# A change to a kernel

A Trainium2 kernel in raw Bass. Each change is traced through the code before it is run; then its result is given, and at the end why.

## The inputs

From the reference program:

~~~python
D_MODEL = 1024
BATCH = 1
SEQ = 1024
DEPTH = 1
N_MIXERS = 2
N_HYENA_LAYERS = (DEPTH + N_MIXERS - 1) // N_MIXERS
N_NA_LAYERS = DEPTH // N_MIXERS
GRID_W = 64
RMS_EPS = 1e-6
HY_SHORT_CONV = 3
HY_EMB_DIM = 33
HY_N_BANDS = (HY_EMB_DIM - 1) // 2
HY_FILTER_WIDTH = 64
HY_FAST_DECAY_PCT = 0.3
HY_SLOW_DECAY_PCT = 1.5
HY_DECAY_TARGET = 1e-2
NA_HEADS = 16
NA_HEAD_DIM = D_MODEL // NA_HEADS
NA_KH = 8
NA_KW = 16
FFN_HIDDEN = -(-8 * D_MODEL // (3 * 256)) * 256
CTX_LEN = 256
GLA_HEADS = 4
GLA_DK = 128
GLA_DV = 256
GLA_KW = GLA_HEADS * GLA_DK
GLA_VW = GLA_HEADS * GLA_DV
GATE_RANK = 16
GATE_NORM = 16.0
CHUNK = 64
ROPE_BASE = 10000.0
POOL_WINDOWS = (2, 4, 8, 16)
POOL_GROUPS = 4
POOL_W = D_MODEL
POOL_GW = POOL_W // POOL_GROUPS
EPS = 1e-6
IN_SPLITS = (GLA_KW, GLA_KW, GLA_VW, GLA_VW, GATE_RANK, GATE_RANK, POOL_W, POOL_W, D_MODEL, D_MODEL)
D_IN = 2 * GLA_KW + 2 * GLA_VW + 2 * GATE_RANK + 2 * POOL_W + 2 * D_MODEL
_drawn_inputs = setup_inputs
def setup_inputs(seed=0):
    out = dict(first_inputs(seed))
    for name, value in second_inputs(seed + 1).items():
        if name != "x":
            out[name + "_2"] = value
    return out
def setup_inputs(seed=0):
    import zlib
    import numpy as np
    out = dict(_drawn_inputs(seed))
    spreads = {}
    factors = {'norm_mix': 2.866,
     'norm_ffn': 10.955,
     'norm_final': 7.892,
     'hy_b_in': 3.208,
     'hy_conv_b': 3.071,
     'hy_f_b1': 8.0,
     'hy_f_b2': 8.0,
     'hy_f_b3': 8.0,
     'hy_f_freq': 8.0,
     'hy_decay': 3.054,
     'b_mod_2': 4.713,
     'hy_b_out': 8.0,
     'ctx_2': 3.375,
     'gla_norm_g_2': 5.334,
     'pool_scale_2': 5.01}
    for name, (base, spread) in spreads.items():
        noise = np.random.default_rng([zlib.crc32(name.encode()), seed]).standard_normal(out[name].shape)
        drawn = base * np.exp(spread * noise) if base else spread * noise
        out[name] = __import__('jax').numpy.asarray(drawn.astype(out[name].dtype))
    for name, factor in factors.items():
        out[name] = (out[name] * factor).astype(out[name].dtype)
    return out
~~~

## The kernel

This version passes the check below. Parts that the changes do not touch are left out, as marked.

~~~python
from contextlib import ExitStack
import numpy as np
import concourse.bass as bass
from concourse import mybir
F32 = mybir.dt.float32
F32R = mybir.dt.float32r
ACT = mybir.ActivationFunctionType
ALU = mybir.AluOpType
ds = bass.ds
P = 128
D = 1024
T = 1024
KT = D // P
TC = 256
# ... lines 15 to 21 stand in the diff
NCH = T // CH
NCC = TC // CH
GATE_NORM = 16.0
CLAMP = 40.0 * GATE_NORM
# ... lines 26 to 29 left out
PAD = 8
# ... lines 31 to 57 left out
def inv_rows(e):
    return max(o for o, j in enumerate(INV) if j[0] == "rows" and j[1] <= 128 * e < j[1] + j[2])
PAIRS = N2 // 2
# ... lines 61 to 67 left out
def sfwd_aux(*job):
    return len([j for j in SFWD[:SFWD.index(job)] if j[0] != "panel"]) + 1
# ... lines 70 to 77 left out
def ztap_aux(*job):
    return len([j for j in ZTAP[:ZTAP.index(job)] if j[0] != "panel"]) + 1
PHASES = [("mlp0", 1, 0), ("zin0", 1, 1), ("zin1", 1, 1), ("norm1", 1, 0), ("zin2", 1, 1), ("mlp1", 1, 0),
          ("zin3", 1, 1), ("mlp2", 1, 0), ("ztap", len(ZTAP), len(ZPANELS)), ("sfwd", len(SFWD), X0_SFWD),
          ("spec", 0, 0), ("inv", len(INV), 0), ("wout", 8, 8), ("first", 1, 1), ("norm2", 1, 0), ("second", 3, 3)]
for _f in range(2, S_END + 1):
# ... lines 84 to 92 stand in the diff
    if _f % 2 == 0:
        RING += [("d", _f - 2, _i) for _i in range(4)]
def item(kind, j, i=0):
    return RING.index((kind, j, i))
Q_JUMP = item("f", S_END - 1)
# ... lines 98 to 101 left out
for _j in range(0, S_END, 2):
# ... lines 103 to 105 left out
PHASES += [("norm3s", 1, 0), ("lrx", 1, 0), ("norm3", 1, 0), ("lr", 1, 1), ("heads", HJ * HEADS, HP * HEADS), ("mixa", 8, 8),
# ... lines 107 to 110 left out
TS = T // 2
J0, N0, A0 = {}, {}, {}
_j = _n_ = 0
for _name, _jobs, _pan in PHASES:
# ... lines 115 to 120 left out
RING_PANELS = N0[f"f{S_END}"] - N0[f"f{S_FIRST}"]
assert N0[f"f{S_FIRST}"] % 2 == 0 and QSLOT[-1] == 3
assert N0["wout"] % 2 == 0
assert V_PANEL % 2 == 0 and HP % 2 == 0
_a = 0
AUX = {"norm1": 1, "mlp0": 1, "mlp1": 1, "mlp2": 1, "ztap": 2 * N2, "sfwd": len(SFWD) - X0_SFWD, "inv": len(INV), "norm2": 1,
       "norm3s": 1, "normc": 1, "lrx": 1, "heads": HA * HEADS, "pool": 8, "norm4": 1, "norm5": 1}
# ... lines 128 to 136 left out
    def wait(self, but=0):
        self.eng.wait_ge(self.sem, self.base + (self.n - but))
    def link(self, ins):
        self.do(ins)
        self.wait()
# ... lines 142 to 146 left out
def program(nc, d, out):
    ctx = ExitStack()
    with ctx:
# ... lines 150 to 152 left out
        def sem(name):
            return ctx.enter_context(nc.semaphore(name))
# ... lines 155 to 161 left out
        RA = RH + 65536
        RX = RA + 65536
        RT = RX + 32768
        assert o_small + 568 <= o_raw and RT + 18880 <= nc.sbuf_usable_end
        K = 1024
# ... lines 167 to 179 left out
        H = at("H", [P, 2, KT, T], RH, F32R)
# ... lines 181 to 190 left out
        crep = at("crep", [P, 2 * D], RA + 56 * K)
# ... lines 192 to 194 left out
        Hf = H[:, :, :, :].bitcast(F32)
        T2h = at("T2h", [P, 2, 4, TS], RA, F32R)
        T2t = at("T2t", [P, 2, 4, TS], RA)
        T3h = at("T3h", [P, 2, 4, TS], RA + 32 * K, F32R)
        T3t = at("T3t", [P, 2, 4, TS], RA + 32 * K)
        T4h = [at("T4hi", [P, 4, TS], RA + 24 * K, F32R), at("T4lo", [P, 4, TS], RA + 56 * K, F32R)]
        T4t = at("T4t", [P, 4, TS], RA + 56 * K)
        S1w, S2w = (at(f"S{x + 1}w", [P, 4, P], RT + 4 * K + 2 * K * x) for x in range(2))
# ... lines 203 to 212 left out
        S = at("S", [P, KT, T], RA)
# ... lines 214 to 231 left out
        CX = at("CX", [P, KT, TC], RA + 56 * K)
        cxacc = at("cxacc", [P, TC], RA + 31 * K)
# ... lines 234 to 254 left out
        OE, SZA, SGA = [KD[0], KD[1]], BB, ROT
        SS = [at("SF", [P, DV], RT + 16 * K), at("SB", [P, DV], RT + 17 * K)]
# ... lines 257 to 259 left out
        W_U = T + 2 * PAD
# ... lines 261 to 283 left out
        panel_done, aux_done = sem("panel_done"), sem("aux_done")
        evac = [sem(f"evac{s}") for s in range(4)]
        act_chain, dve_chain = sem("act_chain"), sem("dve_chain")
# ... lines 287 to 310 left out
        class NormSems:
            def __init__(self, tag, chain=True, split=True, tiles=True):
# ... lines 313 to 317 left out
                if split:
                    self.hi, self.lo = sem(f"hi_{tag}"), sem(f"lo_{tag}")
        n1, n2 = NormSems("mix", tiles=False), NormSems("ffn", tiles=False)
        n3, ncx, n4 = NormSems("x2"), NormSems("ctx"), NormSems("fin2", split=False)
# ... lines 322 to 328 left out
        silu_c = sem("silu_c")
        mod_in = [sem(f"mod_in{m}") for m in range(2)]
        crep_in = vec_in
        mod_used = sem("mod_used")
# ... lines 333 to 349 left out
        skip_made, y_made, y_hi, y_lo = sem("skip_made"), sem("y_made"), sem("y_hi"), sem("y_lo")
        xr_in = sem("xr_in")
        gx_hi, gx_lo, gx0 = n2.hi, n2.lo, KT
# ... lines 353 to 355 left out
        sg_made, ff_prod, ff_hi, ff_lo = (sem(x) for x in ("sg_made", "ff_prod", "ff_hi", "ff_lo"))
        q_hi, q_lo, q_done, q_sum = (arg_made, 3), (tabs_made, N2), (decay_made, N2), (hb_made, 1)
        v1_made, u_made, d_out = (tap_sum, N2), (c_made, 24), (s_made, KT)
        t_sum, t_hi, t_lo = (skip_made, KT), (y_made, KT), (sn_made, PAIRS)
        t1_sum, t1_lo = (y_hi, KT), (y_lo, KT)
        gate_part, silu_part = (n1.sq, KT), (n1.acc, KT + 2)
# ... lines 362 to 367 stand in the diff
            kind, j, i = RING[m]
            if kind == "d":
                return quarter(wraw, i)
            return {0: quarter(wraw, 0), 2: quarter(wraw, 3), 5: quarter(wraw, 1)}[i]
        def panel_of(kind, j):
            return N0[f"{kind}{j}"]
        def raw_landed(n):
            return raw_in[n % 2], 16 * (n // 2 + 1)
        def d_done(j, o):
            if ("d", j, 0) in RING:
                return past(q_done, item("d", j, o // 2) + 1) if o % 2 else past(d_out, D_OUTS[j] + o // 2 + 1)
# ... lines 379 to 381 left out
        def a_tile(f):
            return 4 + f % 2 if f < S_END else f - S_END
        def gate_panel(f):
            return ("first", 0) if f == 0 else ("second", 1) if f == 1 else (f"f{f}", 0)
        def up_panel(f):
            return ("second", 0) if f == 0 else ("second", 2) if f == 1 else (f"f{f}", 1)
        x_spilled, rot_in, cx_in = sem("x_spilled"), sem("rot_in"), sem("cx_in")
# ... lines 389 to 424 left out
        def heads_pe(pe, h, free, panel_mm, first=False):
# ... lines 426 to 585 left out
        def heads_act(act, h, ch, first=False, last=False):
# ... lines 587 to 616 left out
            act.wait_ge(hi_made if first else split_made, h * HP + V_PANEL)
# ... lines 618 to 661 left out
            for e in range(2):
                act.wait_ge(panel_done, h * HP + (N0["heads"] + 5 + e))
                A_(SZA[e][:, :], p(21 + e)[:, :], ACT.Silu).then_inc(evac[slot("heads", 21 + e)], 1)
# ... lines 665 to 697 left out
        def heads_dve(dve, h, ch, first=False, last=False):
# ... lines 699 to 836 left out
            if last:
                for q in range(2):
# ... lines 839 to 841 left out
                    V_.tensor_tensor(A[:, 1, O_ORDER[q], :], TT[q][:, :], A[:, 0, O_ORDER[q], :].bitcast(F32),
                                     ALU.subtract).then_inc(za_lo, 1)
# ... lines 844 to 858 left out
        def _(sp):
# ... lines 860 to 867 left out
            for k in range(2):
                sp.dma_start(X[:, k, :], xv[:, k, :]).then_inc((cx_in, x_in[0])[k], 16)
# ... lines 870 to 882 left out
            def modp(f):
                if f >= 2:
                    sp.wait_ge(mod_used, f - 1)
                sp.dma_start((mw if f < 16 else TT[2:4])[f % 2][:, :], d["modp"][f, :, :]).then_inc(mod_in[f % 2], 16)
            def conditions(crep=crep):
                sp.dma_start(crep[:, :], d["cvec"].to_broadcast([P, 2 * D])).then_inc(crep_in, 16)
            panels(2, 4)
            sp.wait_ge(n1.lo, KT)
# ... lines 891 to 941 left out
            for m in range(N2):
# ... lines 943 to 949 left out
                if m == 11:
# ... lines 951 to 956 left out
                    sp.wait_ge(split_made, N0["wout"])
# ... lines 958 to 967 left out
            sp.wait_ge(panel_done, N0["wout"])
# ... lines 969 to 975 left out
            n = N0["wout"]
# ... lines 977 to 979 left out
            panel(n + 1, (n + 1) % 2)
            sp.wait_ge(ended["pe"], 1)
            sp.wait_ge(ended["act"], 1)
# ... lines 983 to 992 stand in the diff
                for m in fs:
                    if m + 2 < 16:
                        loads.setdefault(N0[f"f{f}"] + 3 + (m - fs[0]) // 2, []).append(m + 2)
            def ff_panel(n):
                name = [x for x, _, k in PHASES if k and N0[x] <= n][-1]
                q = n - N0[name]
                if name == "down2":
# ... lines 1000 to 1007 left out
                    f = int(name[1:])
                    panel(n, n % 2, down_rows[f // 8] - 2 * FPARTS[f // 8] + 2 * (f % 8) + q)
            def split_panels(lo, hi):
# ... lines 1011 to 1025 stand in the diff
            for f in range(S_FIRST, S_END):
                n = N0[f"f{f}"] + 2
                ring_panel(n + 1, "f", f, 2)
                ring_panel(n, "f", f, 5)
                if f % 2 == 0:
# ... lines 1031 to 1038 stand in the diff
            n = N0["lr"]
            for q in range(2):
                sp.wait_ge(split_made, n + q - 1)
                panel(n + q, (n + q) % 2)
# ... lines 1043 to 1102 left out
        def _(pool):
# ... lines 1104 to 1109 left out
            def pair(i, quick=False):
                for s in range(2):
# ... lines 1112 to 1117 left out
                    nc.gpsimd.tensor_tensor(wlo[:, s, :, :], wraw[:, s, :, :], whi[:, s, :, :].bitcast(F32),
                                            ALU.subtract).then_inc(split_made, 1)
            def rest(pairs_lo, pairs_hi):
                with pool.Fori(pairs_lo, pairs_hi) as i:
                    pair(i)
            rest(1, N0["wout"] // 2)
# ... lines 1124 to 1133 left out
            sub, add = ALU.subtract, ALU.add
            tt = nc.gpsimd.tensor_tensor
            def split(n):
                s = n % 2
                pool.wait_ge(*raw_landed(n))
                pool.wait_ge(panel_done, n - 1)
                nc.gpsimd.tensor_copy(whi[:, s, :, :], wraw[:, s, :, :]).then_inc(hi_made, 1)
                pool.wait_ge(hi_made, n + 1)
                tt(wlo[:, s, :, :], wraw[:, s, :, :], whi[:, s, :, :].bitcast(F32), sub).then_inc(split_made, 1)
            n_sum = 0
            def sum_(out, a, b, op):
                nonlocal n_sum
                tt(out, a, b, op).then_inc(t_sum[0], 1)
                n_sum += 1
                return n_sum
            def summed(n):
                pool.wait_ge(*past(t_sum, n))
            def moving_sums(k):
                sum_(T3t[:, 1, k, :], Hf[:, 0, k, TS:T], Hf[:, 1, k, TS:T], add)
                n = sum_(T3t[:, 0, k, :], Hf[:, 0, k + 4, TS:T], Hf[:, 1, k + 4, TS:T], add)
# ... lines 1154 to 1161 stand in the diff
                summed(n)
                return sum_(T4t[:, k, :], T4t[:, k, :], T2t[:, 1, k, :], sub)
# ... lines 1164 to 1170 stand in the diff
                n = sum_(Ht[:, 1, k, TS:T], Hf[:, 0, k, TS:T], Hf[:, 1, k, TS:T], add)
                summed(n)
                n = sum_(Ht[:, 0, k, TS:T], Hf[:, 0, k, 0:TS], Hf[:, 1, k, 0:TS], add)
                summed(n)
                return sum_(Ht[:, 1, k, TS:T], Ht[:, 1, k, TS:T], Ht[:, 0, k, TS:T], sub)
            def first_low(k):
                pool.wait_ge(*past(t_hi, 12 + k + 1))
                tt(H[:, 1, k, TS:T], Ht[:, 1, k, TS:T], Hf[:, 0, k, TS:T], sub).then_inc(t_lo[0], 1)
            def weight_sums(f):
                n, q = panel_of("f", f), 4 * (f - S_FIRST)
                pool.wait_ge(*raw_landed(n + 1))
                if f > S_FIRST:
                    pool.wait_ge(*past(q_lo, item("f", f - 1, 6) + 1))
                tt(S1w[:, :, :], quarter(wraw, 2), quarter(wraw, 3), add).then_inc(q_sum[0], 1)
                pool.wait_ge(*raw_landed(n))
                pool.wait_ge(*past(q_sum, q + 1))
                tt(S2w[:, :, :], S1w[:, :, :], quarter(wraw, 0), sub).then_inc(q_sum[0], 1)
                tt(S3w[:, :, :], quarter(wraw, 0), quarter(wraw, 2), sub).then_inc(q_sum[0], 1)
            def low(m, src):
# ... lines 1190 to 1200 stand in the diff
                low(m + 3, S1w[:, :, :])
                pool.wait_ge(*past(q_sum, q + 3))
                low(m + 4, S3w[:, :, :])
                low(m + 5, raw_quarter(m + 5))
# ... lines 1205 to 1237 stand in the diff
                if f % 2 == 0:
                    m = item("d", f - 2)
                    for i in range(4):
                        low(m + i, raw_quarter(m + i))
            pool.sem_inc(hi_made, RING_PANELS)
            pool.sem_inc(split_made, RING_PANELS)
            n = N0[f"f{S_END}"]
            pool.wait_ge(*past(q_done, item("f", S_END - 1, 3) + 1))
            for k in range(4):
                pool.dma_start(H[:, :, k, TS:T], b12[:, :, k, :]).then_inc(b12_back[0], 16)
            for u in range(2):
                pool.wait_ge(*raw_landed(n + u))
# ... lines 1250 to 1253 left out
            rest(N0[f"d{S_END - 2}"] // 2, N0["lr"] // 2)
            split(N0["lr"])
            pool.wait_ge(n3.acc, KT + 1)
            split(N0["heads"])
            n = N0["heads"] + 1
            pool.wait_ge(*raw_landed(n))
# ... lines 1260 to 1263 left out
            split(n + 1)
# ... lines 1265 to 1267 left out
            rest(V_PANEL // 2 + HEADS * HP // 2, NSPLIT // 2)
# ... lines 1269 to 1277 left out
        def _(pe):
# ... lines 1279 to 1283 left out
            def panel_mm(p, ws, act, width, nk, ready=None, order=range(KT), part=range(KT), pair=(whi, wlo)):
                last = None
                step = min(512, width)
                for q, k in enumerate(order[:nk]):
                    if q not in part:
                        continue
                    if ready is not None:
                        pe.wait_ge(ready[0], ready[1] + q + 1)
# ... lines 1292 to 1297 left out
            def panel_jobs(phase, trips, act, nk=8, ready=None, per=4, order=range(KT)):
                n0 = N0[phase]
                with pe.Fori(0, trips) as i:
                    for u in range(per):
                        pe.wait_ge(split_made, i * per + (n0 + u + 1))
                        free(phase, u, i, per)
                        panel_mm(ps[slot(phase, u)], (n0 + u) % 2, act, T, nk, ready, order).then_inc(panel_done, 1)
# ... lines 1305 to 1325 left out
            def mlp(phase, u, w, src, ready):
                free(phase, u)
                pe.wait_ge(*ready)
# ... lines 1329 to 1521 left out
            def hidden(f):
                ph = f"f{f}"
                for u in range(2):
                    n = N0[ph] + u
                    pe.wait_ge(split_made, n + 1)
                    free(ph, u)
                    p = ps[slot(ph, u)]
                    if f == S_END and u == 0:
                        for c, ks in ((0, range(KT)), (1, (4, 5, 6, 7, 0, 1, 2, 3))):
                            for q, k in enumerate(ks):
                                if c and k == 0:
                                    pe.wait_ge(*past(b12_back, 64))
                                for w, a in ((whi, 0), (whi, 1), (wlo, 0)):
                                    last = mm(p[:, c * TS:(c + 1) * TS], w[:, n % 2, k, :], H[:, a, k, c * TS:(c + 1) * TS],
                                              start=(q == 0 and w is whi and a == 0), stop=(q == KT - 1 and w is wlo))
                    else:
                        last = panel_mm(p, n % 2, H, T, 8)
                    last.then_inc(panel_done, 1)
            def down(j):
                ph, ring = f"d{j}", ("d", j, 0) in RING
                for o in range(KT):
                    if ring:
                        m = item("d", j, o // 2)
# ... lines 1545 to 1553 left out
                    for k in range(2):
                        if o == 0:
                            pe.wait_ge(ff_lo, j + k + 1)
                        for w, a in ((whi, 0), (whi, 1), (wlo, 0)):
                            for c in range(2):
                                last = mm(ps[slot(ph, o)][:, c * TS:(c + 1) * TS], w[:, ws, c0 + k, :],
                                          A[:, a, 4 + k, c * TS:(c + 1) * TS],
                                          start=(k == 0 and w is whi and a == 0), stop=(k == 1 and w is wlo))
                    last.then_inc(d_done(j, o)[0], 1)
            def seven(f):
                ph, m0, q = f"f{f}", item("f", f), f - S_FIRST
# ... lines 1565 to 1570 left out
                            last = mm(bank, w[:, s // 2, 4 * (s % 2) + k, :], moving(r, k),
                                      start=(k == 0 and w is whi and r == 0), stop=(k == 3 and w is wlo))
                    last.then_inc(q_done[0], 1)
                free(ph, 0)
# ... lines 1575 to 1586 stand in the diff
                pe.wait_ge(*past(v1_made, q + 1))
                product(5, a[:, 0:TS], lambda r, k: H[:, r, k + 4, 0:TS])
                pe.wait_ge(*past(u_made, 2 * q + 2))
                product(6, a[:, TS:T], lambda r, k: H[:, r, k + 4, TS:T])
            for f in range(2, S_END + 1):
                if S_FIRST <= f < S_END:
                    seven(f)
                else:
# ... lines 1595 to 1604 stand in the diff
            pe.wait_ge(split_made, N0["lr"] + 1)
            free("lrx", 0)
            ws = N0["lr"] % 2
# ... lines 1608 to 1635 left out
            pe.wait_ge(ncx.lo, KT)
# ... lines 1637 to 1703 left out
        def _(act):
            A_ = nc.scalar.activation
            ch = Steps(act, act_chain)
            def square(n, src, k, ring=TT):
                act.wait_ge(n.acc, k + 1)
                A_(ring[k % 2][:, :], src, ACT.Square).then_inc(n.sq, 1)
# ... lines 1710 to 1713 left out
            def norm_hi(n, hi, shift, ring=TT):
                for k in range(KT):
                    act.wait_ge(n.h, k + 1)
                    A_(hi(k), ring[k % 2][:, :], ACT.Identity, bias=shift(k)).then_inc(n.hi, 1)
            def h_hi(k):
                return H[:, 0, k, :]
            def gained_hi(n, src, dst, gain):
                A_(dst, src, ACT.Copy, scale=gain).then_inc(n.hi, 1)
            act.wait_ge(vec_in, 16)
            ch.link(A_(fbf[:, :], vec[:, VEC["f_b1"]:VEC["f_b1"] + 3], ACT.Copy, scale=vcol("f_freq")))
            for k in range(KT):
                act.wait_ge(x_in[k // 2] if k else cx_in, 16)
# ... lines 1726 to 1869 left out
            def residual_squares(ph, n, src, gain=None):
                with act.Fori(0, 2) as i:
                    for u in range(4):
                        e = i * 4 + u
                        x = src[:, ds(e, 1), :].rearrange("p a t -> p (a t)")
# ... lines 1875 to 1881 left out
            residual_squares("wout", n2, X, "norm_ffn")
            rsqrt(n2)
            act.wait_ge(n2.rb, 1)
            A_(TT[3][:, :], ps[slot("norm2", 0)][:, :], ACT.Copy).then_inc(evac[slot("norm2", 0)], 1)
            def ff_silu(f):
                ph, u = gate_panel(f)
                act.wait_ge(evac[slot(ph, u)], turn(ph, u) + 1)
                A_(TT[0][:, :], TT[0][:, :], ACT.Silu).then_inc(sg_made, 1)
            def ff_high(f):
                if 2 <= f < S_END:
                    act.wait_ge(*d_done(f - 2 - f % 2, KT - 1))
                elif a_tile(f) >= 4 and f > 1:
# ... lines 1894 to 1903 stand in the diff
                A_(H[:, 0, k, TS:T], Ht[:, 1, k, TS:T], ACT.Copy).then_inc(t_hi[0], 1)
            def high(m):
                kind, j, i = RING[m]
                n = panel_of(kind, j)
                if kind == "d":
                    act.wait_ge(*raw_landed(n + i // 2))
                    src = raw_quarter(m)
                elif i in (0, 2, 5):
                    act.wait_ge(*raw_landed(n + (i == 2)))
                    src = raw_quarter(m)
                else:
                    act.wait_ge(*past(q_sum, 4 * (j - S_FIRST) + {1: 2, 3: 1, 4: 3, 6: 4}[i]))
                    src = {1: S2w, 3: S1w, 4: S3w, 6: S2w}[i][:, :, :]
                if QPREV[m] is None:
                    act.wait_ge(panel_done, N0[f"d{S_FIRST - 3}"] + QSLOT[m] // 2 + 1)
                else:
                    act.wait_ge(*past(q_done, QPREV[m] + 1))
                A_(quarter(whi, QSLOT[m]), src, ACT.Copy).then_inc(q_hi[0], 1)
            def highs(lo, hi):
                for m in range(lo, min(hi, len(RING))):
                    high(m)
            def seven_act(f):
                m, q, ph = item("f", f), f - S_FIRST, f"f{f}"
# ... lines 1927 to 1929 left out
                A_(TT[0][:, 0:TS], ps[slot(ph, 0)][:, 0:TS], ACT.Copy).then_inc(v1_made[0], 1)
                highs(m + 5, m + 10)
                act.wait_ge(*past(gate_part, 2 * q + 1))
                A_(TT[0][:, 0:TS], TT[0][:, 0:TS], ACT.Silu).then_inc(silu_part[0], 1)
# ... lines 1934 to 1959 stand in the diff
                seven_act(f)
                if f % 2 == 0:
                    m = item("d", f - 2)
                    highs(m + 4, m + 8)
# ... lines 1964 to 1980 stand in the diff
                    e = i * 4 + u
                    act.wait_ge(evac[slot("down2", u)], turn("down2", u, i, 4) + 1)
                    act.wait_ge(nf1.acc, e + 1)
# ... lines 1984 to 1997 left out
            def hx_hi(k):
                act.wait_ge(n3.h, k + 1)
                A_(H[:, 0, k, :], BB[k % 2][:, :], ACT.Identity, bias=mod[:, k, 0:1]).then_inc(n3.hi, 1)
# ... lines 2001 to 2015 left out
            act.wait_ge(n3.lo, KT - 1)
# ... lines 2017 to 2025 left out
            for q, t in enumerate(O_ORDER):
# ... lines 2027 to 2030 left out
                if t >= KT - 2:
                    src = OE[t % 2]
                else:
                    src = TT[q % 4 if q < 4 else q - 6]
# ... lines 2035 to 2037 left out
                A_(A[:, 0, t, :], src[:, :], ACT.Copy).then_inc(za_hi, 1)
# ... lines 2039 to 2051 left out
            for g in range(4):
# ... lines 2053 to 2060 left out
                for m in range(2):
                    s = slot("pool", 6 * g + 2 + m)
                    act.wait_ge(panel_done, N0["pool"] + 4 * g + 2 + m + 1)
                    A_(TT[m][:, :], ps[s][:, :], ACT.Silu).then_inc(evac[s], 1)
# ... lines 2065 to 2067 left out
            act.wait_ge(crep_in, 48)
            A_(crep2[:, :], crep2[:, :], ACT.Silu).then_inc(silu_c, 1)
            for e in range(KT):
                act.wait_ge(panel_done, N0["gb"] + e + 1)
                if e == KT - 1:
                    act.wait_ge(mod_used, 24)
# ... lines 2074 to 2081 left out
            act.wait_ge(mod_used, 24)
# ... lines 2083 to 2122 left out
        def _(dve):
# ... lines 2124 to 2128 left out
            def add_square(n, k, acc, tile, tiles=2):
                dve.wait_ge(n.sq, k + 1)
                V_.tensor_tensor(acc, acc, tile, ALU.add).then_inc(n.acc, 1)
                dve.wait_ge(n.acc, k + (tiles + 1))
# ... lines 2133 to 2145 left out
            def norm_tiles(n, phase, src, gain, hi=None, lo=None, shift=None, ring=TT, width=T):
                r = ps[slot(phase, 0)][:, 0:width]
                def low(k):
                    dve.wait_ge(n.hi, k + 1)
                    V_.scalar_tensor_tensor(out=lo(k), in0=ring[k % 2][:, :], scalar=shift(k), in1=hi(k).bitcast(F32),
                                            op0=ALU.add, op1=ALU.subtract).then_inc(n.lo, 1)
                dve.wait_ge(n.rb, 1)
                for k in range(KT):
                    if k >= 2 and hi is not None:
                        dve.wait_ge(n.lo, k - 1)
# ... lines 2156 to 2182 left out
            def gained_lo(n, e, src, lo, hi, gain):
                dve.wait_ge(n.hi, e + 1)
                V_.scalar_tensor_tensor(out=lo, in0=src, scalar=gain, in1=hi.bitcast(F32), op0=ALU.mult, op1=ALU.subtract
                                        ).then_inc(n.lo, 1)
# ... lines 2187 to 2309 left out
            def y_lo_of(e):
                dve.wait_ge(y_hi, e + 1)
                V_.tensor_tensor(A[:, 1, e, :], TT[2 + e % 2][:, :], A[:, 0, e, :].bitcast(F32), ALU.subtract
                                 ).then_inc(y_lo, 1)
            for e in range(KT):
                o = INV.index(("tile", e))
# ... lines 2316 to 2330 left out
            sum_start(n2, TT[2][:, :])
            dve.wait_ge(xr_in, 16)
            with dve.Fori(0, 2) as i:
                for u in range(4):
                    e = i * 4 + u
                    dve.wait_ge(panel_done, e + (N0["wout"] + 1))
                    x = X[:, ds(e, 1), :].rearrange("p a t -> p (a t)")
                    V_.scalar_tensor_tensor(out=x, in0=ps[slot("wout", u)][:, :], scalar=vcol("b_out", e), in1=x,
                                            op0=ALU.add, op1=ALU.add).then_inc(evac[slot("wout", u)], 1)
                    dve.wait_ge(evac[slot("wout", u)], turn("wout", u, i, 4) + 1)
                    gained_lo(n2, e, x, H[:, 1, ds(e, 1), :].rearrange("p a t -> p (a t)"),
# ... lines 2342 to 2347 stand in the diff
                gs, us = slot(ga, gu), slot(ua, uu)
                dve.wait_ge(panel_done, N0[ga] + gu + 1)
                V_.tensor_tensor(TT[0][:, :], ps[gs][:, :], TT[3][:, :], ALU.mult).then_inc(evac[gs], 1)
                dve.wait_ge(panel_done, N0[ua] + uu + 1)
                V_.tensor_tensor(TT[2][:, :], ps[us][:, :], TT[3][:, :], ALU.mult).then_inc(evac[us], 1)
                dve.wait_ge(evac[us], turn(ua, uu) + 1)
                dve.wait_ge(sg_made, f + 1)
                V_.tensor_tensor(TT[2][:, :], TT[2][:, :], TT[0][:, :], ALU.mult).then_inc(ff_prod, 1)
            def ff_low(f):
                dve.wait_ge(ff_hi, f + 1)
                V_.tensor_tensor(A[:, 1, a_tile(f), :], TT[2][:, :], A[:, 0, a_tile(f), :].bitcast(F32),
                                 ALU.subtract).then_inc(ff_lo, 1)
                dve.wait_ge(ff_lo, f + 1)
            def d_evac(j, o):
                ph = f"d{j}"
                dve.wait_ge(*d_done(j, o))
                V_.tensor_tensor(X[:, o, :], ps[slot(ph, o)][:, :], X[:, o, :], ALU.add).then_inc(evac[slot(ph, o)], 1)
            def seven_dve(f):
                ph, m, q = f"f{f}", item("f", f), f - S_FIRST
                sa_, sb_ = slot(ph, 0), slot(ph, 1)
                a, b = ps[sa_], ps[sb_]
                ca_, cb2 = slice(0, TS), slice(TS, T)
# ... lines 2370 to 2372 left out
                if f % 2 == 0:
                    ff_low(f - 1)
# ... lines 2375 to 2394 left out
            def first_sum(k):
                ch.link(V_.tensor_tensor(Ht[:, 1, k, TS:T], Hf[:, 0, k, TS:T], Hf[:, 1, k, TS:T], ALU.add))
                ch.link(V_.tensor_tensor(Ht[:, 0, k, TS:T], Hf[:, 0, k, 0:TS], Hf[:, 1, k, 0:TS], ALU.add))
                V_.tensor_tensor(Ht[:, 1, k, TS:T], Ht[:, 1, k, TS:T], Ht[:, 0, k, TS:T], ALU.subtract
                                 ).then_inc(t1_sum[0], 1)
            def first_low(k):
# ... lines 2401 to 2409 stand in the diff
                    i_ = V_.tensor_tensor_reduce(mprod[:, :], mw[f % 2][:, :], crep[:, w * D:(w + 1) * D], 1.0, 0.0,
                                                 ALU.mult, ALU.add, macc[:, f % 8, w:w + 1])
                    if w:
                        i_.then_inc(mod_used, 1)
                        dve.wait_ge(mod_used, f + 1)
                    else:
                        ch.link(i_)
                if f % 8 == 7:
# ... lines 2418 to 2427 stand in the diff
                        d_evac(f - 2, o)
                        if f == S_FIRST - 1:
                            if o == 0:
# ... lines 2431 to 2438 left out
                ff_low(f)
            for f in range(S_FIRST, S_END):
                seven_dve(f)
                if f % 2 == 0:
                    for o in range(KT):
                        d_evac(f - 2, o)
# ... lines 2445 to 2452 stand in the diff
                                     ALU.mult))
# ... lines 2454 to 2469 stand in the diff
            sum_start(nf1, TT[2][:, :], 1)
            sum_start(n3, TT[3][:, :], 1)
            def down_out(e):
                dve.wait_ge(panel_done, N0["down2"] + e + 1)
                V_.tensor_tensor(X[:, e, :], ps[slot("down2", e)][:, :], X[:, e, :], ALU.add
                                 ).then_inc(evac[slot("down2", e)], 1)
                dve.wait_ge(evac[slot("down2", e)], turn("down2", e) + 1)
            def gx_low(e):
                dve.wait_ge(gx_hi, gx0 + e + 1)
                V_.scalar_tensor_tensor(out=H[:, 1, e, :], in0=X[:, e, :], scalar=gfm[:, e:e + 1],
                                        in1=H[:, 0, e, :].bitcast(F32), op0=ALU.mult, op1=ALU.subtract
                                        ).then_inc(gx_lo, 1)
            def squares_added(e):
                add_square(nf1, e, TT[2][:, :], TT[0][:, :], 1)
                add_square(n3, e, TT[3][:, :], TT[1][:, :], 1)
# ... lines 2485 to 2501 left out
            def hx(k):
                if k >= 2:
                    dve.wait_ge(n3.lo, k - 1)
                V_.scalar_tensor_tensor(out=BB[k % 2][:, :], in0=X[:, k, :], scalar=gfm[:, k:k + 1],
                                        in1=R3[:, :], op0=ALU.mult, op1=ALU.mult).then_inc(n3.h, 1)
            def hx_lo(k):
                dve.wait_ge(n3.hi, k + 1)
                V_.scalar_tensor_tensor(out=H[:, 1, k, :], in0=BB[k % 2][:, :], scalar=mod[:, k, 0:1],
                                        in1=H[:, 0, k, :].bitcast(F32), op0=ALU.add, op1=ALU.subtract).then_inc(n3.lo, 1)
# ... lines 2511 to 2535 left out
            for q, t in enumerate(O_ORDER):
# ... lines 2537 to 2540 left out
                src = OE[t % 2] if t >= KT - 2 else TT[q % 4 if q < 4 else q - 6]
                dve.wait_ge(za_hi, q + 1)
                V_.tensor_tensor(A[:, 1, t, :], src[:, :], A[:, 0, t, :].bitcast(F32), ALU.subtract).then_inc(za_lo, 1)
# ... lines 2544 to 2558 left out
            for g, w in enumerate(POOL_WINDOWS):
                dve.wait_ge(pool_in, 32 * (g + 1))
                for u in range(2):
                    s = slot("pool", 6 * g + u)
                    dve.wait_ge(evac[s], turn("pool", 6 * g + u) + 1)
                    src, span, width, q = up[u], 1, W_U, 0
                    while span < w:
# ... lines 2566 to 2568 left out
                        src, span, q = dst, span * 2, q + 1
                    lo = PAD - w // 2
                    ch.link(V_.tensor_tensor(pd[u][:, :], src[:, lo:lo + T], icnt[:, :], ALU.mult))
                    V_.tensor_tensor(pd[u][:, :], pd[u][:, :], up[u][:, PAD:PAD + T], ALU.subtract).then_inc(pd_made, 1)
                    dve.wait_ge(pd_made, 2 * g + u + 1)
                for m in range(2):
# ... lines 2575 to 2580 left out
                    V_.tensor_tensor(A[:, 1, 2 * g + m, :], TT[2 + m][:, :], A[:, 0, 2 * g + m, :].bitcast(F32),
                                     ALU.subtract).then_inc(pb_lo, 1)
                    dve.wait_ge(pb_lo, 2 * g + m + 1)
            dve.wait_ge(silu_c, 2)
# ... lines 2585 to 2646 left out
def _constants():
# ... lines 2648 to 2663 left out
    r, n2 = np.arange(P)[:, None], np.arange(N2)[None, :]
# ... lines 2665 to 2698 left out
    for g, wd in enumerate(POOL_WINDOWS):
        lo = np.clip(tt - wd // 2, 0, T - 1)
        hi = np.clip(tt + (wd - 1 - wd // 2), 0, T - 1)
        icnt[g] = 1.0 / (hi - lo + 1)
    f4 = lambda x: np.ascontiguousarray(x, np.float32)
    return {"cst": cst, "feat": f4(feat), "kfft": f4(kf.reshape(GROUPS, P, 5 * P)), "cos": f4(cos), "sin": f4(sin),
            "icnt": f4(icnt)}
def _layout(x):
# ... lines 2707 to 2732 left out
    def add(w, f, rows=slice(None)):
# ... lines 2734 to 2751 left out
    low = np.zeros((D, 48), np.float32)
# ... lines 2753 to 2755 left out
    for h in range(HEADS):
        add(wi2[:, q_:k_], h)
        add(wi2[:, k_:v_], h)
        first = (N0["heads"] + 2) % 2
# ... lines 2760 to 2774 left out
    modp = np.ascontiguousarray(g["w_mod_2"][0].T).reshape(24, P, D)
# ... lines 2776 to 2794 left out
~~~

## The check

Each version is built for the chip and then run in the instruction-level simulator with its race detector on. The run must end, and the outputs must be finite and agree with the reference within bounds. A version can fail by a data race, a semaphore race, a deadlock, NaN or inf, wrong values, a read of memory that it has not written, or a refusal by the build. The simulator fills memory that was never written with NaN and refuses most reads of bytes that still belong to an earlier tile.

## Change 1, to the kernel above

~~~diff
--- before.py
+++ after.py
@@ -15,7 +15,7 @@
 F = 2816
 FPARTS = (8, 8, 6)
 FTILES = F // P
-S_FIRST, S_END = 9, 16
+S_FIRST, S_END = 3, 16
 EPS = 1e-6
 HEADS, DK, DV = 4, 128, 256
 CH = 128
@@ -84,9 +84,9 @@
     PHASES += [(f"f{_f}", 2, 2)]
     if _f % 2 == 0:
         PHASES += [(f"d{_f - 2}", 8, 2)]
-PHASES += [("f17", 2, 2), ("normc", 1, 0)] + [(f"f{_f}", 2, 2) for _f in range(18, FTILES)]
-PHASES += [("normcb", 1, 0), ("down2", 8, 8)]
-MOD_AT = {_f: range(4 * (_f - 2), 4 * (_f - 1)) for _f in range(2, 6)}
+PHASES += [(f"f{_f}", 2, 2) for _f in range(S_END + 1, FTILES - 1)]
+PHASES += [("normc", 1, 0), (f"f{FTILES - 1}", 2, 2), ("normcb", 1, 0), ("down2", 8, 8)]
+MOD_AT = {_f: range(4 * (_f - S_END), 4 * (_f - S_END) + 4) for _f in range(S_END, S_END + 4)}
 RING = []
 for _f in range(S_FIRST, S_END):
     RING += [("f", _f, _i) for _i in range(7)]
@@ -362,6 +362,7 @@
         b12_moved, b12_back = feat_in, (y_late, 16 * len(Y_HALVES))
         def past(sem_base, n):
             return sem_base[0], sem_base[1] + n
+        T_ORDER = (0, 2, 3, 1)
         def quarter(w, s):
             return w[:, s // 2, 4 * (s % 2):4 * (s % 2) + 4, :]
         def raw_quarter(m):
@@ -983,10 +984,6 @@
             sp.wait_ge(ended["dve"], 1)
             sp.dma_start(X[:, :, :], xv).then_inc(xr_in, 16)
             panels(N0["wout"] + 2, N0["second"] + 1)
-            sp.wait_ge(panel_done, N0["wout"] + 8)
-            conditions()
-            modp(0)
-            modp(1)
             down_rows = [N0["first"] + 16, N0["first"] + 40, N0["first"] + 60]
             loads = {}
             for f, fs in MOD_AT.items():
@@ -1011,15 +1008,18 @@
                 for n in range(lo, hi):
                     for f in loads.get(n, ()):
                         modp(f)
+                    if n == N0["f20"] + 1:
+                        sp.wait_ge(mod_used, 16)
+                        sp.wait_ge(cx_in, 16)
+                        sp.dma_start(CX[:, :, :], d["ctxT"].rearrange("(k p) t -> p k t", p=P)).then_inc(cx_in, 16)
                     sp.wait_ge(split_made, n - 1)
                     ff_panel(n)
             panels(N0["second"] + 1, N0["second"] + 3)
-            split_panels(N0["f2"], N0["f4"])
             sp.wait_ge(n2.lo, KT)
             for a in range(2):
                 sp.dma_start(b12[:, a, :, :], Hf[:, a, 0:4, TS:T]).then_inc(b12_moved, 16)
             n = N0[f"f{S_FIRST}"]
-            split_panels(N0["f4"], n + 2)
+            split_panels(N0["f2"], n + 2)
             def ring_panel(n, kind, j, i):
                 sp.wait_ge(*past(q_lo, item(kind, j, i) + 1))
                 ff_panel(n)
@@ -1031,8 +1031,9 @@
                     ring_panel(n + 2, "d", f - 2, 1)
                     ring_panel(n + 3, "d", f - 2, 3)
             sp.wait_ge(*past(q_done, len(RING)))
-            sp.wait_ge(cx_in, 16)
-            sp.dma_start(CX[:, :, :], d["ctxT"].rearrange("(k p) t -> p k t", p=P)).then_inc(cx_in, 16)
+            conditions()
+            modp(0)
+            modp(1)
             split_panels(N0[f"f{S_END}"] + 2, N0["lr"])
             sp.wait_ge(aux_done, A0["ztap"] + 2 * N2)
             sp.dma_start(wup_h[:, :], d["wup"][:, 0:DK]).then_inc(wup_in, 16)
@@ -1154,8 +1155,6 @@
                 sum_(T2t[:, 1, k, :], Hf[:, 0, k, 0:TS], Hf[:, 1, k, 0:TS], add)
                 summed(n)
                 n = sum_(T3t[:, 1, k, :], T3t[:, 0, k, :], T3t[:, 1, k, :], sub)
-                if k == 0:
-                    pool.wait_ge(mod_used, 16)
                 sum_(T4t[:, k, :], Hf[:, 0, k + 4, 0:TS], Hf[:, 1, k + 4, 0:TS], add)
                 summed(n)
                 n = sum_(T2t[:, 1, k, :], T2t[:, 1, k, :], T3t[:, 1, k, :], add)
@@ -1164,7 +1163,7 @@
             def moving_low(k):
                 for q, (lo, hi) in enumerate(((T3h[:, 1, k, :], T3h[:, 0, k, :]), (T2h[:, 1, k, :], T2h[:, 0, k, :]),
                                               (T4h[1][:, k, :], T4h[0][:, k, :]))):
-                    pool.wait_ge(*past(t_hi, 3 * k + q + 1))
+                    pool.wait_ge(*past(t_hi, 3 * T_ORDER.index(k) + q + 1))
                     src = (T3t[:, 1, k, :], T2t[:, 1, k, :], T4t[:, k, :])[q]
                     tt(lo, src, hi.bitcast(F32), sub).then_inc(t_lo[0], 1)
             def first_sums(k):
@@ -1190,11 +1189,12 @@
                 pool.wait_ge(*past(q_hi, m + 1))
                 s = QSLOT[m]
                 tt(quarter(wlo, s), src, quarter(whi, s).bitcast(F32), sub).then_inc(q_lo[0], 1)
-            def weight_quarters(f):
+            def weight_quarters(f, made=0):
                 m, q = item("f", f), 4 * (f - S_FIRST)
-                low(m, raw_quarter(m))
-                pool.wait_ge(*past(q_sum, q + 2))
-                low(m + 1, S2w[:, :, :])
+                if not made:
+                    low(m, raw_quarter(m))
+                    pool.wait_ge(*past(q_sum, q + 2))
+                    low(m + 1, S2w[:, :, :])
                 pool.wait_ge(*past(q_lo, m + 2))
                 tt(S2w[:, :, :], quarter(wraw, 1), S2w[:, :, :], sub).then_inc(q_sum[0], 1)
                 low(m + 2, raw_quarter(m + 2))
@@ -1205,33 +1205,32 @@
                 pool.wait_ge(*past(q_sum, q + 4))
                 low(m + 6, S2w[:, :, :])
             s0 = S_FIRST
-            rest(N0["wout"] // 2, N0[f"f{s0 - 3}"] // 2)
-            for u in range(2):
-                split(N0[f"f{s0 - 3}"] + u)
-            moving_sums(0)
-            split(N0[f"d{s0 - 5}"])
-            moving_low(0)
-            split(N0[f"d{s0 - 5}"] + 1)
-            moving_sums(1)
-            split(N0[f"f{s0 - 2}"])
-            moving_low(1)
-            split(N0[f"f{s0 - 2}"] + 1)
+            n = N0["first"]
+            rest(N0["wout"] // 2, (n + 2) // 2)
+            split(n + 2)
+            pool.wait_ge(n2.lo, KT)
             moving_sums(2)
-            split(N0[f"f{s0 - 1}"])
+            split(n + 3)
+            moving_sums(3)
+            split(n + 4)
             moving_low(2)
-            split(N0[f"f{s0 - 1}"] + 1)
-            moving_sums(3)
-            split(N0[f"d{s0 - 3}"])
             moving_low(3)
-            split(N0[f"d{s0 - 3}"] + 1)
+            for u in range(5, 8):
+                split(n + u)
+            pool.wait_ge(*past(t1_sum, 2))
             pool.wait_ge(panel_done, N0[f"f{s0 - 1}"] + 2)
             pool.wait_ge(b12_moved, 64)
             for k in range(2):
                 first_sums(k)
+            n, m = N0[f"f{s0}"], item("f", s0)
+            pool.wait_ge(*raw_landed(n))
+            low(m, raw_quarter(m))
             weight_sums(s0)
+            pool.wait_ge(*past(q_sum, 2))
+            low(m + 1, S2w[:, :, :])
             for k in range(2):
                 first_low(k)
-            weight_quarters(s0)
+            weight_quarters(s0, 2)
             for f in range(s0 + 1, S_END):
                 weight_sums(f)
                 weight_quarters(f)
@@ -1575,12 +1574,13 @@
                 product(0, a[:, 0:TS], lambda r, k: H[:, r, k, 0:TS])
                 free(ph, 1)
                 if q == 0:
-                    pe.wait_ge(*past(t_lo, 12))
+                    pe.wait_ge(*past(t_lo, 6))
+                    pe.wait_ge(*past(t1_lo, 6))
                 product(1, b[:, TS:T], lambda r, k: T2h[:, r, k, :])
                 product(2, b[:, 0:TS], lambda r, k: T4h[r][:, k, :])
                 if q == 0:
-                    pe.wait_ge(*past(t_lo, 14))
-                    pe.wait_ge(*past(t1_lo, 2))
+                    pe.wait_ge(*past(t_lo, 8))
+                    pe.wait_ge(*past(t1_lo, 8))
                 product(3, a[:, TS:T], lambda r, k: H[:, r, k, TS:T])
                 pe.wait_ge(*past(u_made, 2 * q + 1))
                 product(4, b[:, TS:T], lambda r, k: T3h[:, r, k, :])
@@ -1595,10 +1595,10 @@
                     hidden(f)
                 if f % 2 == 0:
                     down(f - 2)
-            hidden(17)
+            for f in range(S_END + 1, FTILES - 1):
+                hidden(f)
             norm_sums("normc", (cxacc, ncx, KT + 2), width=TC)
-            for f in range(18, FTILES):
-                hidden(f)
+            hidden(FTILES - 1)
             free("normcb", 0)
             norm_spread("normcb", ncx, cr, TC)
             panel_jobs("down2", 2, A, nk=FTILES - S_END, ready=(ff_lo, S_END))
@@ -1894,10 +1894,10 @@
                     act.wait_ge(*d_done(S_END - 2, KT - 1))
                 act.wait_ge(ff_prod, f + 1)
                 A_(A[:, 0, a_tile(f), :], TT[2][:, :], ACT.Copy).then_inc(ff_hi, 1)
-            def moving_high(k):
+            def moving_high(k, ready):
+                act.wait_ge(*ready)
                 for q, (hi, src) in enumerate(((T3h[:, 0, k, :], T3t[:, 1, k, :]), (T2h[:, 0, k, :], T2t[:, 1, k, :]),
                                                (T4h[0][:, k, :], T4t[:, k, :]))):
-                    act.wait_ge(*past(t_sum, 7 * k + 7))
                     A_(hi, src, ACT.Copy).then_inc(t_hi[0], 1)
             def first_high(k, ready):
                 act.wait_ge(*ready)
@@ -1934,26 +1934,20 @@
                 highs(m + 10, m + 11)
                 act.wait_ge(*past(gate_part, 2 * q + 2))
                 A_(TT[0][:, TS:T], TT[0][:, TS:T], ACT.Silu).then_inc(sg_made, 1)
-            for f in range(2):
-                ff_silu(f)
-                ff_high(f)
-            act.wait_ge(crep_in, 32)
-            A_(crep[:, :], crep[:, :], ACT.Silu).then_inc(silu_c, 1)
-            for f in range(2, S_FIRST - 1):
-                ff_silu(f)
-                if f == S_FIRST - 3:
-                    moving_high(0)
-                    moving_high(1)
-                if f == S_FIRST - 2:
-                    moving_high(2)
-                ff_high(f)
-            ff_silu(S_FIRST - 1)
-            moving_high(3)
+            moving_high(0, past(t1_sum, 1))
+            moving_high(2, past(t_sum, 7))
+            ff_silu(0)
+            ff_high(0)
+            moving_high(3, past(t_sum, 14))
+            moving_high(1, past(t1_sum, 2))
+            ff_silu(1)
+            ff_high(1)
+            ff_silu(2)
             high(0)
-            first_high(0, past(t_sum, 28 + 3))
-            first_high(1, past(t_sum, 28 + 6))
-            first_high(2, past(t1_sum, 1))
-            first_high(3, past(t1_sum, 2))
+            first_high(0, past(t_sum, 14 + 3))
+            first_high(1, past(t_sum, 14 + 6))
+            first_high(2, past(t1_sum, 3))
+            first_high(3, past(t1_sum, 4))
             ff_high(S_FIRST - 1)
             highs(1, 4)
             for f in range(S_FIRST, S_END):
@@ -1964,17 +1958,19 @@
                     ff_high(f)
                 else:
                     ff_high(f)
-            ff_silu(S_END)
-            ff_high(S_END)
+            act.wait_ge(crep_in, 32)
+            A_(crep[:, :], crep[:, :], ACT.Silu).then_inc(silu_c, 1)
+            for f in range(S_END, FTILES - 2):
+                ff_silu(f)
+                ff_high(f)
             act.wait_ge(cx_in, 32)
             for k in range(KT):
                 square(ncx, CX[:, k, :], k, SS)
-            ff_silu(17)
-            ff_high(17)
+            ff_silu(FTILES - 2)
+            ff_high(FTILES - 2)
             rsqrt(ncx, 2, cv, cr)
-            for f in range(18, FTILES):
-                ff_silu(f)
-                ff_high(f)
+            ff_silu(FTILES - 1)
+            ff_high(FTILES - 1)
             norm_hi(ncx, lambda k: HC[0][:, k, :], lambda k: mod[:, k, 1:2], SS)
             with act.Fori(0, 2) as i:
                 for u in range(4):
@@ -2342,6 +2338,16 @@
                               H[:, 0, ds(e, 1), :].rearrange("p a t -> p (a t)"), vcol("norm_ffn", e))
                     add_square(n2, e, TT[2][:, :], TT[u % 2][:, :])
             norm_rstd(n2, "norm2", nv[:, 0:8], nr[:, 0:8], nq[:, 0:8])
+            def moving_sums(k):
+                ch.link(V_.tensor_tensor(T3t[:, 1, k, :], Hf[:, 0, k, TS:T], Hf[:, 1, k, TS:T], ALU.add))
+                ch.link(V_.tensor_tensor(T3t[:, 0, k, :], Hf[:, 0, k + 4, TS:T], Hf[:, 1, k + 4, TS:T], ALU.add))
+                ch.link(V_.tensor_tensor(T2t[:, 1, k, :], Hf[:, 0, k, 0:TS], Hf[:, 1, k, 0:TS], ALU.add))
+                ch.link(V_.tensor_tensor(T3t[:, 1, k, :], T3t[:, 0, k, :], T3t[:, 1, k, :], ALU.subtract))
+                ch.link(V_.tensor_tensor(T4t[:, k, :], Hf[:, 0, k + 4, 0:TS], Hf[:, 1, k + 4, 0:TS], ALU.add))
+                ch.link(V_.tensor_tensor(T2t[:, 1, k, :], T2t[:, 1, k, :], T3t[:, 1, k, :], ALU.add))
+                V_.tensor_tensor(T4t[:, k, :], T4t[:, k, :], T2t[:, 1, k, :], ALU.subtract).then_inc(t1_sum[0], 1)
+            dve.wait_ge(n2.lo, KT)
+            moving_sums(0)
             dve.wait_ge(evac[slot("norm2", 0)], turn("norm2", 0) + 1)
             def ff_product(f):
                 (ga, gu), (ua, uu) = gate_panel(f), up_panel(f)
@@ -2401,9 +2407,19 @@
                 dve.wait_ge(*past(t_hi, 12 + k + 1))
                 V_.tensor_tensor(H[:, 1, k, TS:T], Ht[:, 1, k, TS:T], Hf[:, 0, k, TS:T], ALU.subtract
                                  ).then_inc(t1_lo[0], 1)
-            for f in range(2):
-                ff_product(f)
-                ff_low(f)
+            def moving_low(k):
+                for q, (lo, src, hi) in enumerate(((T3h[:, 1, k, :], T3t[:, 1, k, :], T3h[:, 0, k, :]),
+                                                   (T2h[:, 1, k, :], T2t[:, 1, k, :], T2h[:, 0, k, :]),
+                                                   (T4h[1][:, k, :], T4t[:, k, :], T4h[0][:, k, :]))):
+                    dve.wait_ge(*past(t_hi, 3 * T_ORDER.index(k) + q + 1))
+                    V_.tensor_tensor(lo, src, hi.bitcast(F32), ALU.subtract).then_inc(t1_lo[0], 1)
+            ff_product(0)
+            moving_low(0)
+            ff_low(0)
+            moving_sums(1)
+            ff_product(1)
+            moving_low(1)
+            ff_low(1)
             def modulation(f, mw=mw, crep=crep, mprod=mprod):
                 dve.wait_ge(mod_in[f % 2], 16 * (f // 2 + 1))
                 for w in range(2):
@@ -2418,10 +2434,7 @@
                     ch.link(V_.tensor_tensor(mod[:, f - 7:f + 1, :], macc[:, :, :],
                                              vec[:, VEC["b_mod"] + f - 7:VEC["b_mod"] + f + 1].unsqueeze(2)
                                              .to_broadcast([P, 8, 2]), ALU.add))
-            dve.wait_ge(silu_c, 1)
             for f in range(2, S_FIRST):
-                for m in MOD_AT.get(f, ()):
-                    modulation(m)
                 ff_product(f)
                 if f % 2 == 0:
                     for o in range(KT):
@@ -2445,8 +2458,15 @@
                     ff_low(f)
             dve.sem_inc(panel_done, RING_PANELS)
             ff_low(S_END - 1)
-            ff_product(S_END)
-            ff_low(S_END)
+            dve.wait_ge(silu_c, 1)
+            for f in range(S_END, FTILES - 2):
+                for m in MOD_AT[f]:
+                    modulation(m)
+                ff_product(f)
+                ff_low(f)
+                if f == S_END:
+                    for o in range(KT):
+                        d_evac(S_END - 2, o)
             ch.link(V_.tensor_scalar(mgs[:, :, :], mod[:, 8:16, :], 1.0, None, ALU.add))
             ch.link(V_.tensor_tensor(mgs[:, :, :], mgs[:, :, :],
                                      vec[:, VEC["norm2"]:VEC["norm2"] + 8].unsqueeze(2).to_broadcast([P, 8, 2]),
@@ -2454,16 +2474,14 @@
             ch.link(V_.tensor_tensor(gfm[:, :], mgs[:, :, 0], vec[:, VEC["norm_final"]:VEC["norm_final"] + 8],
                                      ALU.mult))
             sum_start(ncx, cxacc[:, :])
-            for o in range(KT):
-                d_evac(S_END - 2, o)
-                add_square(ncx, o, cxacc[:, :], SS[o % 2][:, :])
-            ff_product(17)
-            ff_low(17)
+            for k in range(KT):
+                add_square(ncx, k, cxacc[:, :], SS[k % 2][:, :])
+            ff_product(FTILES - 2)
+            ff_low(FTILES - 2)
             norm_rstd(ncx, "normc", cv[:, :], cr[:, :], cq[:, :])
             dve.sem_inc(evac[slot("normc", 0)], 1)
-            for f in range(18, FTILES):
-                ff_product(f)
-                ff_low(f)
+            ff_product(FTILES - 1)
+            ff_low(FTILES - 1)
             norm_tiles(ncx, "normcb", lambda k: CX[:, k, :], lambda k: mgs[:, k, 1:2],
                        lambda k: HC[0][:, k, :], lambda k: HC[1][:, k, :], lambda k: mod[:, k, 1:2], SS, TC)
             dve.wait_ge(ncx.h, KT)
~~~

### Trace

1. The hunks in the diff's order.
- `S_FIRST` goes from 9 to 3, so `RING`, its panels, `q_*` counts and slots `QSLOT` change.
- `PHASES` moves `normc` from after f17 to between f20 and f21. `MOD_AT` moves to f16..f19.
- `T_ORDER` is new.
- SP: `conditions()`, `modp(0)` and `modp(1)` move after the ring. CX loads at `N0["f20"]+1`. b12 is saved before the f2 panels load.
- Pool: the `mod_used` wait is removed, `moving_low` is indexed by `T_ORDER`, `weight_quarters` takes `made`, and the prologue is rewritten for k=2,3 only.
- PE: waits on `t_lo` and `t1_lo`, and the order of `normc`.
- ACT: `moving_high` takes its wait; the prologue and tail are reordered.
- DVE: own `moving_sums`/`moving_low` for k=0,1; modulation, d14 evacuation and ctx squares move.

2. Ring shape. f3..f15 give 13*7=91 and d2..d12 give 6*4=24, so `len(RING)`=115 (it was 49+12=61). Does `assert ... QSLOT[-1] == 3` still hold? 61 and 115 differ by 2 modulo 4, so a fixed jump at `Q_JUMP` would break it, while one computed from the length would not. Lines 98 to 101 are left out, so this stays open. `N0["f3"]` is first+8: first 1, second 3, f2 2, d0 2. `N0["wout"]` is asserted even and wout adds 8, so that half of the assert holds.

3. `high(m)` uses `N0[f"d{S_FIRST - 3}"]`, now d0, which exists and holds the last two panels before f3. `d_done(0, ...)` finds d0 outside `RING` and so falls to the left-out branch, as d6 did. The `f == S_FIRST - 1` test sits under `f % 2 == 0`; f=2 is even, so it still fires.

4. Memory of the early moving sums. T2 is RA..16K, T3 is RA+32K..48K, T4hi is RA+24K..32K, T4lo is RA+56K..64K. A at RA holds y for wout. Can PE still be reading it? DVE does `dve.wait_ge(n2.lo, KT)` and Pool `pool.wait_ge(n2.lo, KT)`. The eighth `n2.lo` follows the eighth wout evacuation, which waited for `panel_done`, so all wout matmuls have ended. ACT reaches T only through `t1_sum` or `t_sum`. Tiles 4 and 5 (16..24K and 48..56K) of f0, f1 do not overlap T.

5. Pool panels, n=`N0["first"]`. `rest` handles up to n+1, then split n+2, n+3, n+4, n+5..n+7. That is each panel once up to N0[f3]=n+8, and `split` waits for `panel_done` n-1 each time.

6. Counts. Pool sums: 7 for k=2, 7 for k=3, then 3 each for the first sums, totals 14, 17, 20. ACT waits for 7, 14, 14+3, 14+6. DVE `t1_sum`: moving 0 and 1 give 1, 2; first_sum(2),(3) give 3, 4, and ACT waits for 3 and 4. `t_hi` order is 0,2,3,1, and `T_ORDER.index` yields 0,3,1,2 for k=0,1,2,3, so k=2 waits 4..6, k=3 7..9, k=1 10..12. First highs are 13..16, as `12 + k + 1` asks. `t_lo`: 6 then 8. `t1_lo`: 6 then 8. PE asks exactly these.

7. Are all seven sums complete at `t_sum` 7? That count needs every increment. On DVE, six are `ch.link` and the seventh increments `t1_sum`; no same-engine read follows unwaited.

8. Cycle in the prologue? DVE does sums(0), then in `ff_product(0)` blocks on `sg_made` 1. ACT first needs `t1_sum` 1 (done) and `t_sum` 7; Pool needs only the first panel done and `n2.lo`. Then `ff_silu(0)` runs. DVE `moving_low(0)` needs `t_hi` 3 (done), and `ff_low(0)` needs `ff_high(0)`. ACT then waits for 14: Pool needs `split(n+3)`, that is the first `second` job. `t1_sum` 2 comes after `ff_low(0)`. `ff_product(1)` needs `ff_silu(1)`, which follows. No cycle.

9. H overwrites. Pool's first sums write H[..., 0..1, TS:T], which DVE's `moving_sums(1)` reads: closed by `past(t1_sum, 2)`. Hidden(2) is closed by `panel_done` f2+2 and b12 by `b12_moved`. DVE's first_sum(2),(3) write what Pool's sums 2,3 read. Lines 2431 to 2438 are left out, but they sit after `d_evac(0, 0)`, whose data needs panel n+6, split after Pool's internally waited sums. Ordered through PE.

10. Pool `low(m)`, `weight_sums`, `low(m+1)` now precede `first_low`. `low(m+1)` needs `high(1)`, issued after four first_highs and `ff_high(2)`. Those need the Pool and DVE first sums and d0's completion, none of which needs Pool's `first_low`; `high(1)` needs `q_sum` 2, already made. `weight_quarters(s0, 2)` skips exactly the two made.

11. crep at RA+56K shares T4lo. `conditions()` follows `past(q_done, len(RING))`, so the last product on T4 is done. S1w..S3w are also finished. The placement of mw and mprod is left out. ACT waits for `crep_in` 32, DVE for `silu_c` 1.

12. modp schedule: 2,3 at f16+3 (d14's second panel); 4,5 at f17; 6,7 at f18+1; 8,9 at f19; 10,11 at f19+1; 12,13 at f20; 14,15 at f20+1. modp(6) waits for `mod_used` 5, met by modulation(4) in f17, whose data came at f17. Reaching f18+1 needs f17's first panel split, hence d14's first panel consumed; DVE evacuates d14 at f16, before f17's modulations. modp(14) waits for 13, met in f19 with data from f20+0. `mod_used` 16 then needs only 14 and 15, already issued. No cycle.

13. CX overwrites crep only after `mod_used` 16, so the last reader is done. `cx_in` reaches 32 after the earlier 16. cxacc at RA+31K is in tile 7, unused by f16..f21 (tiles 0..5). `gfm` and `mgs` read mod 8..15 after f19. PE's `normc` after hidden(20) needs squares that ACT makes after f19; DVE adds them before `ff_product(20)`. `rsqrt` and `norm_rstd` both follow f20. hidden(20) does not need normc.

14. Operands of the added DVE sums are SBUF on 128 partitions, fp32 in and out, with the F32R splits as in the Pool version, so they are legal. Seven-product tiles grow from 7 to 13, which costs some rounding; the three-term splits keep it small.

15. Weighing. Every printed count and buffer handover closes. The riskiest new access is the overwrite of H[:, :, 0:2, TS:T] against DVE's reads, closed by `pool.wait_ge(*past(t1_sum, 2))`; next is crep over T4lo, closed by the `q_done` wait. What stays open is the unseen `QSLOT` rule and the placement of mw. The forecast is a pass, with a build-time assert or an unseen overlap as the remaining danger.

Verdict before the run: it passes the check (chance of passing: 76 in 100).

### Result

The version passed the check. It also gave the right result on a Trainium2 chip.

## Why change 1 passed

A near version failed with a data race:

~~~text
RaceCondition: Single-core race (core 0)
WRITE(Ht_80) without proper synchronization with prior op READ(H_63) which is DVE instruction #309, but this WRITE is only synchronized with DVE instructions through #304.
Prior Instruction I-15797 : DVE TensorTensor wait:S[ff_lo]>=1 out=[dt.float32@T3t_84_set+2560:[[4096, 128], [1, 512]]] in=[dt.float32@H_63_set+1536:[[16384, 128], [1, 512]], dt.float32@H_63_set+9728:[[16384, 128], [1, 512]]] op=AluOpType.add  update:S[dve_chain]++1
[cut]
~~~

From that version to this one:

~~~diff
--- before.py
+++ after.py
@@ -1218,4 +1218,5 @@
             for u in range(5, 8):
                 split(n + u)
+            pool.wait_ge(*past(t1_sum, 2))
             pool.wait_ge(panel_done, N0[f"f{s0 - 1}"] + 2)
             pool.wait_ge(b12_moved, 64)
~~~

Change 1 splits the moving sums between two engines. DVE's `moving_sums(1)` reads `H[..., 1, TS:T]`, and Pool's `first_sums(1)` later overwrites those bytes in place. Pool's other waits right before its first sums do not cover that read: `panel_done` at f2+2 speaks for PE and for the DVE work PE waited on, and `b12_moved` speaks for SP's copies.

The near version lacks `pool.wait_ge(*past(t1_sum, 2))`. Its message names DVE #309, which writes `T3t` at 2560 = 2048 + 512 and reads `H` at 1536 = 1024 + 512 and at 9728 = 8192 + 1536. That is k = 1, the first add of `moving_sums(1)`, waiting on `ff_lo>=1` as after `ff_low(0)`. The `Ht` write was ordered with DVE only through #304. The message does not name the writer; it is likely Pool's `first_sums(1)`.

The added line works because the second `t1_sum` increment sits on the seventh operation of `moving_sums(1)`, after six `ch.link` waits, so all its reads are complete. The deciding rule comes from the code and the message: an in-place write needs a wait that covers the other engine's last read. The skill overview likewise calls engines independent and unsynced access a hazard.

ACT takes k = 0 and 1 from `t1_sum`, k = 2 and 3 from `t_sum`, and `T_ORDER` matches that order.

The trace in hindsight. The forecast was right. Step 9 decided it: it names DVE's `moving_sums(1)` read against Pool's first sums and closes it with `past(t1_sum, 2)`, the line the near version lacks. Recounted: ring 91 + 24 = 115, `t_sum` 7, 14, 17, 20, and the `T_ORDER` waits 3, 12, 6, 9 for k = 0, 1, 2, 3, with PE's waits 6 and 6, then 8 and 8. Steps 2, 9 and 11 leaned on left-out lines (`QSLOT`, the lines after `d_evac(0, 0)`, the placement of `mw`). The pass settles the build assert on `QSLOT`, and the simulator found no overlap or race in the other two; the chip gave the right result as well.

To carry over. When part of a precomputation moves to a second engine while the first still overwrites the sources in place, look for a wait before the overwrite that covers the second engine's last read; a matmul count or a DMA count does not speak for it unless what raised the count had itself waited for that read.
